# A change to a kernel

A Trainium2 kernel in raw Bass. Each change is traced through the code before it is run; then its result is given, and at the end why.

## The inputs

From the reference program:

~~~python
D_MODEL = 1024
BATCH = 1
SEQ = 256
DEPTH = 2
D_FF = 2816
CONV_K = 4
SSM_EXPAND = 2
SSM_INNER = SSM_EXPAND * D_MODEL
SSM_HEAD_DIM = 64
SSM_HEADS = SSM_INNER // SSM_HEAD_DIM
SSM_GROUPS = 4
SSM_STATE = 128
SSM_CONV_DIM = SSM_INNER + 2 * SSM_GROUPS * SSM_STATE
SSM_CHUNK = 128
DN_HEADS = 8
DN_HEAD_K = 128
DN_HEAD_V = 128
DN_K_DIM = DN_HEADS * DN_HEAD_K
DN_V_DIM = DN_HEADS * DN_HEAD_V
DN_CONV_DIM = 2 * DN_K_DIM + DN_V_DIM
DN_CHUNK = 64
IN_SPLIT_SIZES = (SSM_INNER, SSM_CONV_DIM, SSM_HEADS,
                  DN_CONV_DIM, DN_V_DIM, DN_HEADS, DN_HEADS,
                  D_MODEL, D_MODEL)
IN_DIM = sum(IN_SPLIT_SIZES)
EPS = 1e-6
CHUNK = 64
RET_HEADS = 4
RET_QK_DIM = 256
RET_V_DIM = 512
RET_QK_W = RET_HEADS * RET_QK_DIM
RET_V_W = RET_HEADS * RET_V_DIM
ROPE_THETA = 10000.0
CONV_CH = D_MODEL
CONV_WIDTH = 31
MEM_LEN = 256
X_HEADS = 4
X_HEAD_DIM = D_MODEL // X_HEADS
FFN_DIM = 2816
FFN_CONV_WIDTH = 3
IN_W = sum(IN_SPLITS)
RMS_EPS = 1e-6
def setup_inputs(seed=0):
    out = dict(first_inputs(seed))
    for name, value in second_inputs(seed + 1).items():
        if name != "x":
            out[name + "_2"] = value
    return out
def setup_inputs(seed=0):
    import zlib
    import numpy as np
    out = dict(_drawn_inputs(seed))
    spreads = {}
    factors = {'ssm_norm': 2.739,
     'dn_norm': 4.633,
     'ffn2_norm': 3.786,
     'b_gate_2': 8.0,
     'ret_gn_g_2': 6.023,
     'conv_ln_g_2': 5.057,
     'conv_ln_b_2': 5.543,
     'b_conv_out_2': 3.311,
     'norm_xattn_g_2': 8.0,
     'norm_mem_g_2': 8.0,
     'norm_ffn_g_2': 2.771,
     'ffn_dw_b_2': 4.072,
     'norm_final_g_2': 2.834}
    for name, (base, spread) in spreads.items():
        noise = np.random.default_rng([zlib.crc32(name.encode()), seed]).standard_normal(out[name].shape)
        drawn = base * np.exp(spread * noise) if base else spread * noise
        out[name] = __import__('jax').numpy.asarray(drawn.astype(out[name].dtype))
    for name, factor in factors.items():
        out[name] = (out[name] * factor).astype(out[name].dtype)
    return out
~~~

## The kernel

This version passes the check below. Parts that the changes do not touch are left out, as marked.

~~~python
from contextlib import ExitStack
from itertools import islice
import numpy as np
import concourse.bass as bass
from concourse import mybir
F32 = mybir.dt.float32
I32 = mybir.dt.int32
BF16 = mybir.dt.bfloat16
ACT = mybir.ActivationFunctionType
ALU = mybir.AluOpType
AX = mybir.AxisListType
P = 128
S = 256
NT = S // P
D = 1024
KD = D // P
DEPTH = 2
FF = 2816
KF = FF // P
# ... lines 20 to 40 left out
X_HEADS = 4
# ... lines 42 to 45 left out
    at = 0
# ... lines 47 to 67 left out
        self.order, self.at, self.nth, self.banks = [], {}, {}, banks
# ... lines 69 to 77 left out
    def read(self, *key):
        return self.nth[key]
    def bank(self, *key):
        return self.banks[self.at[key] % len(self.banks)]
def many(L, name, n, reader, first=0):
    return [((L, name, i), reader) for i in range(first, first + n)]
def both(L, name, n):
    return [((L, name, (i, b)), "dve") for i in range(n) for b in range(2)]
HALF = KF // 2
PAIRS = KD // 2
GROUPS = 4
class Sems:
    def __init__(self, ctx, nc):
        self.nc, self.all = nc, []
        def sem(name):
            self.all.append(ctx.enter_context(nc.semaphore(name)))
# ... lines 94 to 112 left out
        self.chain_read_act = sem("chain_read_act")
# ... lines 114 to 122 left out
        self.dve_step = sem("dve_step")
# ... lines 124 to 163 left out
        self.max_ready = sem("max_ready")
# ... lines 165 to 184 left out
    def clear(self):
        first, n = self.all[0].num, len(self.all)
        assert [s.num for s in self.all] == list(range(first, first + n))
        self.nc.gpsimd.sem_clear(range(first, first + n))
# ... lines 189 to 211 left out
        self.e, self.sems, self.banks, self.seen = e, sems, banks, Seen()
SUM_OF = {3: 0, 1: 1, 2: 2, 4: 3}
class Tensor:
    def __init__(self, e, sems, banks, ring, xT, ones, sums, raw, weighted):
        self.e, self.sems, self.banks, self.ring, self.xT, self.ones, self.sums = e, sems, banks, ring, xT, ones, sums
# ... lines 217 to 232 left out
    def open_chain(self, *key):
# ... lines 234 to 237 left out
        if j >= n:
            before, reader = CHAIN.order[j - n]
            if reader == "act":
                self.e.wait_ge(self.sems.chain_read_act, CHAIN.read(*before))
# ... lines 242 to 245 left out
        c, at = divmod(self.used, TILES)
# ... lines 247 to 251 left out
    def chunk(self):
        c, at = divmod(self.used, TILES)
# ... lines 254 to 257 left out
        elif c:
# ... lines 259 to 267 left out
    def product(self, key, acts, norm=None, ready=None):
        bank = self.open_bulk(*key)
        for m in range(2):
            for k in range(KD):
                if norm is not None and m == 0:
                    self.e.wait_ge(self.sems.x_ready, scaled(norm) + k + 1)
                if ready and m == 0:
                    ready(k)
                ins = self.mm(bank[:, m * S:(m + 1) * S], self.tile(), acts[:, k, :], k == 0, k == KD - 1)
        ins.then_inc(self.sems.bulk_done, 1)
    def part(self, key, acts, tiles, half):
        if half == 0:
            self.held = self.open_bulk(*key)
        for k in range(half * tiles // 2, (half + 1) * tiles // 2):
            ins = self.mm(self.held[:, 0:S], self.tile(), acts[:, k, :], k == 0, k == tiles - 1)
        if half:
            ins.then_inc(self.sems.bulk_done, 1)
    def features(self, key, acts, tiles, ready=None):
        bank = self.open_bulk(*key)
        for k in range(tiles):
            if ready:
# ... lines 289 to 295 stand in the diff
        a = lambda i, g: self.whole[:, (i * GROUPS + g) * P:(i * GROUPS + g + 1) * P]
        s = lambda i, g: sums.s[:, f % 2, SUM_OF[i], g * P:(g + 1) * P]
        part = lambda bank, i: bank[:, i * P:(i + 1) * P]
        def product(bank, i, weights, what, fresh, stop):
            for g in at:
                if ready:
                    ready(what, g)
                both = (acts(what, g), weights(g)) if by_token else (weights(g), acts(what, g))
                ins = self.mm(part(bank, i), *both, fresh and g == at[0], stop and g == at[-1])
            return ins
        def summed(n):
            e.wait_ge(sems.sum_by_pool if f in BY_POOL else sems.sum_by_dve, 4 * SUMMED[f] + n)
        def finished(ins):
            if last:
# ... lines 310 to 316 stand in the diff
                product(Y, 1, lambda g: s(1, g), "T1", False, False)
            finished(product(X, 2, lambda g: s(2, g), "T2", False, last))
            product(Y, 2, lambda g: s(3, g), "T3", False, False)
            if not new:
                product(Y, 1, lambda g: s(1, g), "T1", False, False)
            finished(product(Y, 0, lambda g: a(3, g), "T4", False, last))
        else:
            product(Y, 0, lambda g: a(3, g), "T4", first, False)
            summed(2)
            product(Y, 2, lambda g: s(3, g), "T3", False, False)
            summed(3)
            finished(product(X, 2, lambda g: s(2, g), "T2", False, last))
            product(Y, 1, lambda g: s(1, g), "T1", False, False)
            summed(4)
            finished(product(Y, 3, lambda g: s(4, g), "B22", False, last))
    def opening(self, outs, done, n, again=False):
        e, sems = self.e, self.sems
# ... lines 334 to 338 left out
        for at, (m, k) in enumerate(order):
# ... lines 340 to 353 left out
    def by_seven(self, L, name, n, sums, norm=None, by_token=False, opens=True):
        e, sems = self.e, self.sems
        where = by_sums(self.xT, sums.tx)
        made = {"T1": 1, "T2": 2, "T3": 3, "T4": 4}
        def ready(what, g):
            if what in ("B11", "B21"):
                e.wait_ge(sems.x_ready, scaled(norm) + g + 1 + (GROUPS if what == "B21" else 0))
            elif g == 0 and what in made:
                e.wait_ge(sems.tx_by_dve, TOKENS_FROM[L, name] + made[what])
        for i in range(n) if isinstance(n, int) else n:
            X, Y = self.open_bulk(L, name, (i, 0)), self.open_bulk(L, name, (i, 1))
            if opens and norm is not None and i < OPENING[norm]:
                self.opening((X[:, 0:S], Y[:, 0:S]), (True, True), norm, i > 0)
# ... lines 367 to 369 left out
            new = norm is not None and i == (OPENING[norm] if opens else 0)
            self.seven(sums, FAST_FROM[L, name] + i, range(GROUPS), X, Y, lambda what, g: where[what](g), True, True,
                       ready if new else None, new, by_token)
    def feed_out(self, L, name, feed_name, hid):
        e, sems, th = self.e, self.sems, self.sums.th
        r = feed(L, feed_name)
        group = 0
        for j in range(PAIRS):
            X, Y = self.open_bulk(L, name, (j, 0)), self.open_bulk(L, name, (j, 1))
            k = 0
            while k < HALF:
                chunk, at = divmod(group, GROUPS)
                count = min(GROUPS - at, HALF - k)
                k0 = k - at
                where = {"B11": lambda g: hid[:, k0 + g, 0:P], "B21": lambda g: hid[:, HALF + k0 + g, 0:P],
                         "B22": lambda g: hid[:, HALF + k0 + g, P:S], "T1": lambda g: th[0][:, k0 + g, :],
                         "T2": lambda g: th[1][:, k0 + g, :], "T3": lambda g: th[2][:, k0 + g, :],
                         "T4": lambda g: th[3][:, k0 + g, :]}
# ... lines 388 to 397 stand in the diff
        e, sems = self.e, self.sems
        bank = self.open_chain("ss", n)
        tiles = range(KD)
        if n in ADDED:
            e.wait_ge(sems.squares_added, ADDED[n])
            tiles = [0, *range(FOLDED[n], KD)]
        squares = self.weighted if n == CLOSE1 + 1 else self.xT
        for k in tiles:
            if n not in (0, CLOSE1 + 1):
# ... lines 407 to 417 stand in the diff
            ins = self.mm(banks[m][:, 0:S], w[:, i * P:(i + 1) * P], acts[:, k, :], k == 0, k == KD - 1)
            if k == KD - 1:
                ins.then_inc(sems.bulk_done, 1)
        where = by_sums(acts, sums.tx)
        made = {"T1": 1, "T2": 2, "T3": 3, "T4": 4}
        def summed(what, g):
            if g == 0 and what in made:
                e.wait_ge(sems.tx_by_dve, TOKENS_FROM[L, name] + made[what])
        for i in range(1, PAIRS):
            X, Y = self.open_bulk(L, name, (i, 0)), self.open_bulk(L, name, (i, 1))
            self.seven(sums, FAST_FROM[L, name] + i, range(GROUPS), X, Y, lambda what, g: where[what](g), True, True,
                       summed if i == 1 else None, i == 1)
def by_sums(x, tx):
    return {"B11": lambda g: x[:, g, 0:P], "B21": lambda g: x[:, GROUPS + g, 0:P], "B22": lambda g: x[:, GROUPS + g, P:S],
            "T1": lambda g: tx[0][:, g, :], "T2": lambda g: tx[1][:, g, :], "T3": lambda g: tx[2][:, g, :],
            "T4": lambda g: tx[3][:, g, :]}
def stream(e, sems, parts, ring, before):
    c = 0
    for dram, n in parts:
        for i in range(n):
# ... lines 438 to 443 left out
            elif c:
# ... lines 445 to 450 left out
def bulk_jobs():
    spec = []
    for L in range(DEPTH):
        spec += both(L, "ffn1", KF) + both(L, "down1", PAIRS)
        for i in range(12):
            spec += [((L, "xbc_7", (BY_SEVEN.index(i), b)), "dve") for b in range(2)] if i in BY_SEVEN else many(L, "xbc", 1, "act" if i > 1 else "dve", i)
        for i in range(8):
            spec += [((L, "z_7", (Z_SEVEN.index(i), b)), "dve") for b in range(2)] if i in Z_SEVEN else many(L, "z_s", 1, "dve", i)
        for i in range(12):
            spec += [((L, "q_7", (Q_SEVEN.index(i), b)), "dve") for b in range(2)] if i in Q_SEVEN else many(L, "qkv", 1, "act", i)
        spec += both(L, "z_d", 4) + both(L, "gate_s", 3)
        spec += many(L, "branch_s", 1, "dve") + many(L, "gate_d", 4, "act") + many(L, "gate_s", 1, "act", 3) + many(L, "branch_s", 7, "dve", 1)
        spec += both(L, "branch_d", PAIRS) + both(L, "w_out", PAIRS)
        spec += both(L, "ffn2", KF) + both(L, "down2", PAIRS)
    for L in range(DEPTH, 2 * DEPTH):
        spec += both(L, "c_in", 8) + both(L, "q", 4) + both(L, "k", 4) + both(L, "v", 8)
        spec += both(L, "g", 8) + both(L, "gates", 8)
        spec += many(L, "kx", 4, "act") + [((L, "vx", (0, t)), "act") for t in range(NT)]
        spec += many(L, "ret_out", 8, "dve") + [((L, "vx", (1, t)), "act") for t in range(NT)]
        spec += both(L, "conv_out", PAIRS) + both(L, "mix_out", PAIRS)
        spec += both(L, "qx", X_HEADS) + both(L, "xo_out", PAIRS)
        spec += both(L, "up", KF) + both(L, "down", PAIRS)
    return spec
def chain_jobs():
    ss = lambda n: [(("ss", n), "act")]
    spec = ss(0)
    for L in range(DEPTH):
# ... lines 478 to 485 left out
        spec += many(L, "cb", SSM_GROUPS, "dve") + many(L, "seg", 3, "act")
# ... lines 487 to 493 left out
        spec += many(L, "kv_rows", 4, "dve") + [((L, "beta", 0), "dve")]
        spec += many(L, "g_seg", 4, "dve") + many(L, "kk", 4, "dve") + many(L, "kq", 4, "dve")
        spec += many(L, "kv_rows", 4, "dve", 4)
        spec += many(L, "at32", 2, "dve") + [((L, "x32", 0), "act")] + many(L, "tat32", 2, "act")
        spec += many(L, "at64", 2, "dve") + many(L, "tat64", 2, "act")
        spec += many(L, "u0", 2, "act") + many(L, "wt", 2, "act") + many(L, "state", 2, "act") + many(L, "v1", 2, "act")
        spec += many(L, "o", 4, "act") + many(L, "o_norm", 4, "act")
# ... lines 501 to 505 left out
    for L in range(DEPTH, 2 * DEPTH):
        spec += many(L, "scores", 2, "dve")
        for hd in range(RET_HEADS):
            spec += many(L, "ov", 2, "act", 2 * hd)
            if hd + 2 < RET_HEADS:
# ... lines 511 to 518 stand in the diff
CHAIN = Jobs(chain_jobs(), (4, 5, 6, 7))
CHUNKS1 = 33 + 12 + 12 + 8 + 4 + 4 + 4 + 8 + 4 + 4 + 33
CHUNKS2 = 8 + 4 + 4 + 8 + 8 + 8 + 4 + 4 + 8 + 4 + 4 + 4 + 4 + 33
FEEDS = ["ffn1", "ffn2"] * DEPTH + ["up"] * DEPTH
FAST, FAST_FROM, TOKENS_FROM, PARTS_FROM = [], {}, {}, {}
def loads(c):
    return c // RING + (c % RING > 0)
def multiply_fast(L, name, at, chunks, parts, tokens, state=[0, 0], opening=0):
    FAST_FROM[L, name] = len(FAST) - opening
# ... lines 528 to 531 left out
for _L in range(DEPTH):
# ... lines 533 to 535 left out
    multiply_fast(_L, "z_7", _L * CHUNKS1 + 45, Z_SEVEN, len(Z_SEVEN), False)
# ... lines 537 to 543 left out
for _L in range(DEPTH, 2 * DEPTH):
# ... lines 545 to 553 left out
    multiply_fast(_L, "qx", _at + CHUNKS2 - 33 - 2 * PAIRS, X_HEADS, X_HEADS, True, opening=1)
    multiply_fast(_L, "xo_out", _at + CHUNKS2 - 33 - PAIRS, PAIRS, PAIRS, True, opening=1)
    multiply_fast(_L, "up", _at + CHUNKS2 - 33, KF, KF, True, opening=1)
    multiply_fast(_L, "down", _at + CHUNKS2 - KF // 2, KF // 2, PAIRS, False)
BY_POOL = {FAST_FROM[_L, "xbc_7"] + _i for _L in range(DEPTH) for _i in range(len(BY_SEVEN))}
# ... lines 559 to 561 left out
class Seven:
    def __init__(self, arena, s, tx, c, th=None):
# ... lines 564 to 569 left out
        if th is not None:
            self.high = c[:, :, 2 * S + P:]
            self.th = [tiles(th + i * HALF * P, HALF) for i in range(4)]
FAST_AT = 16384
TX_AT = FAST_AT + 2 * 4 * GROUPS * P
TH_AT = TX_AT + 4 * GROUPS * P
C_AT = TH_AT + 4 * HALF * P
assert C_AT + 2 * (3 * S + P) <= 30448
class First:
    def __init__(self, arena, small):
        self.at = 0
# ... lines 581 to 603 left out
        self.seven_z = Seven(arena, 40 * S + 24 * S, 40 * S + 40 * S, sums_at + 4096)
        self.seven_z.part = tmp[:, 0:2 * P].rearrange("p (s n) -> p s n", s=2)
        self.seven_q = Seven(arena, 40 * S + 24 * S, 40 * S + 40 * S, sums_at + 4096)
        self.seven_q.part = self.seven_z.part
# ... lines 608 to 612 left out
        self.at = top
# ... lines 614 to 645 left out
        at = 0
# ... lines 647 to 674 left out
def norm_by_act(a, m, n, gain=None):
    e, sems, seen, bk = a.e, a.sems, a.seen, a.banks
# ... lines 677 to 698 left out
    for i, dst, guard in ([(n + 1, m.rstd, EPS * EPS), (n, m.rstd_closed, EPS)] if n == CLOSE1 else [(n, m.rstd, EPS)]):
        e.wait_ge(sems.chain_done, CHAIN.filled("ss", i))
        e.activation(dst, bk[CHAIN.bank("ss", i)][:, 0:S], ACT.Ln, scale=1.0 / D, bias=guard).then_inc(sems.chain_read_act, 1)
        e.wait_ge(sems.chain_read_act, CHAIN.read("ss", i))
        e.activation(dst, dst, ACT.Exp, scale=-0.5).then_inc(sems.rstd_ready, 1)
        e.wait_ge(sems.rstd_ready, seen.up("rstd_ready"))
def norm_by_dve(v, m, n, gain):
    e, sems = v.e, v.sems
# ... lines 707 to 714 left out
    e, sems = v.e, v.sems
# ... lines 716 to 725 left out
OPENING = {n: 1 + (n == 0) for n in range(CLOSE2)}
# ... lines 727 to 735 left out
    e, sems, seen, bk = v.e, v.sems, v.seen, v.banks
# ... lines 737 to 743 left out
            e.wait_ge(sems.dve_step, seen["dve_step"])
# ... lines 745 to 755 left out
                    e.wait_ge(sems.dve_step, seen["dve_step"])
# ... lines 757 to 763 left out
    e, sems, seen = v.e, v.sems, v.seen
# ... lines 765 to 768 left out
        e.wait_ge(sems.dve_step, seen.up("dve_step"))
# ... lines 770 to 776 left out
def part_by_act(a, seven, L, name, i, before=None):
    e, sems = a.e, a.sems
# ... lines 779 to 784 left out
def opened_by_dve(v, m, L, name, low, high, i=0):
    e, sems, bk = v.e, v.sems, v.banks
# ... lines 787 to 790 left out
    e, sems, bk = v.e, v.sems, v.banks
# ... lines 792 to 795 left out
    e, sems, seen = a.e, a.sems, a.seen
# ... lines 797 to 806 left out
def last_weights_by_dve(v, seven, ring, f):
    e, sems, c = v.e, v.sems, FAST[f]
    w = ring[:, c % RING, :].rearrange("p (i n) -> p i n", i=4)
    s = seven.s[:, f % 2]
    e.wait_ge(sems.sum_by_dve, 4 * SUMMED[f] + 3)
    e.tensor_tensor(s[:, 3, :], w[:, 1, :], s[:, 2, :], ALU.add).then_inc(sems.sum_by_dve, 1)
def weights_by_dve(v, seven, ring, f, last=True):
    e, sems, c = v.e, v.sems, FAST[f]
    w = ring[:, c % RING, :].rearrange("p (i n) -> p i n", i=4)
    s = seven.s[:, f % 2]
    e.wait_ge(sems.w_loaded[c % RING], 16 * loads(c))
    if f >= 2:
        e.wait_ge(sems.w_used, FAST[f - 2] + 1)
    e.tensor_tensor(s[:, 0:2, :], w[:, 2:3, :].to_broadcast([P, 2, GROUPS * P]), w[:, 0:4:3, :], ALU.add).then_inc(sems.sum_by_dve, 2)
    e.wait_ge(sems.sum_by_dve, 4 * SUMMED[f] + 2)
    e.tensor_tensor(s[:, 2, :], s[:, 1, :], w[:, 0, :], ALU.add).then_inc(sems.sum_by_dve, 1)
    if last:
        last_weights_by_dve(v, seven, ring, f)
def weights_by_pool(g, seven, ring, f):
    e, sems, c = g.e, g.sems, FAST[f]
# ... lines 827 to 840 left out
    e, sems = v.e, v.sems
# ... lines 842 to 848 left out
def join(v, seven, L, name, i, high=None, in_place=False, to=None):
    e, sems, seen, bk = v.e, v.sems, v.seen, v.banks
    X, Y = (bk[BULK.bank(L, name, (i, b))].rearrange("p (i n) -> p i n", n=P) for b in range(2))
# ... lines 852 to 856 left out
    e.tensor_tensor(quarter[:, 0:2, 0, :], twice(a), X[:, 1:3, :], ALU.add).then_inc(sems.bulk_read_dve, 1)
    e.wait_ge(sems.bulk_done, BULK.filled(L, name, (i, 1)))
    e.wait_ge(sems.bulk_read_dve, BULK.read(L, name, (i, 0)))
    e.tensor_tensor(quarter[:, 0:2, 1, :], twice(u), Y[:, 1:3, :], ALU.subtract).then_inc(sems.dve_step, 1)
    if in_place:
        high = c[:, 1, :]
    last = (seven.high[:, i % 2] if high is None else high).rearrange("p (t n) -> p t n", n=P)
    e.wait_ge(sems.dve_step, seen.up("dve_step"))
    e.tensor_tensor(last, Y[:, 0:2, :], twice(w), ALU.subtract).then_inc(sems.dve_step, 1)
    seen.up("dve_step")
    e.tensor_tensor(quarter[:, 0, 1, :], quarter[:, 0, 1, :], Y[:, 3, :], ALU.add).then_inc(sems.bulk_read_dve, 1)
def ffn_by_dve(v, L, job, m, ring, opened=False):
    e, sems = v.e, v.sems
# ... lines 870 to 884 left out
def down_by_dve(v, m, L, name, n, scale, ring, ahead=0):
    e, sems, seen = v.e, v.sems, v.seen
# ... lines 887 to 903 left out
                            e.wait_ge(sems.dve_step, seen["dve_step"])
# ... lines 905 to 911 left out
    e, sems, seen = v.e, v.sems, v.seen
# ... lines 913 to 917 left out
        e.wait_ge(sems.dve_step, seen.up("dve_step"))
# ... lines 919 to 922 left out
                e.wait_ge(sems.dve_step, seen.up("dve_step"))
            else:
                ins.then_inc(sems.squares_added, 1)
def feed_by_pool(g, m, L, job):
    e, sems = g.e, g.sems
    r = feed(L, job)
    def hidden(k):
        low, high, th = m.hid[:, k, :], m.hid[:, HALF + k, :], [t[:, k, :] for t in m.seven.th]
        e.wait_ge(sems.hid_ready, KF * r + HALF + k + 1)
# ... lines 932 to 939 left out
def first_act(a, m, m2, L, par):
    e, sems, seen, bk = a.e, a.sems, a.seen, a.banks
# ... lines 942 to 1005 left out
    def z_tanh(i):
        if i in Z_SEVEN:
            nth = Z_SEVEN.index(i)
            part_by_act(a, m.seven_z, L, "z_7", nth)
            e.wait_ge(sems.bulk_read_dve, BULK.read(L, "z_7", (nth, 1)))
# ... lines 1011 to 1020 left out
    def decay(p):
# ... lines 1022 to 1030 left out
        ins.then_inc(sems.chain_read_act, 1)
        e.wait_ge(sems.chain_read_act, CHAIN.read(L, "seg", p))
# ... lines 1033 to 1048 left out
    for p in range(STEPS):
# ... lines 1050 to 1063 left out
        if p in Y_NORM_AT:
            g = Y_NORM_AT.index(p)
            e.wait_ge(sems.chain_done, CHAIN.filled(L, "y_norm", g))
            e.activation(m.rn_s[:, g, :], bk[CHAIN.bank(L, "y_norm", g)][:, 0:S], ACT.Copy).then_inc(sems.chain_read_act, 1)
    e.preload_act_table_set(LN_EXP)
    e.wait_ge(sems.chain_read_act, CHAIN.read(L, "y_norm", SSM_GROUPS - 1))
    e.activation(m.rn_s, m.rn_s, ACT.Ln, scale=1.0 / 512, bias=EPS).then_inc(sems.act_step, 1)
    e.wait_ge(sems.act_step, seen.up("act_step"))
    e.activation(m.rn_s, m.rn_s, ACT.Exp, scale=-0.5).then_inc(sems.rnorm_ready, 1)
# ... lines 1073 to 1077 left out
    seven = m.seven_x
    for name, dst, before in (("z_d", m.z_d, None), ("gate_s", m.gate_s, "z_d")):
# ... lines 1080 to 1106 left out
    def rnorm(name, i, dst, scale, guard):
        e.wait_ge(sems.chain_done, CHAIN.filled(L, name, i))
        b = bk[CHAIN.bank(L, name, i)]
        e.activation(dst, b[:, :], ACT.Ln, scale=scale, bias=guard).then_inc(sems.chain_read_act, 1)
        e.wait_ge(sems.chain_read_act, CHAIN.read(L, name, i))
        e.activation(dst, dst, ACT.Exp, scale=-0.5).then_inc(sems.rnorm_ready, 1)
# ... lines 1113 to 1131 left out
        for hd in range(2 * i, 2 * i + 2):
# ... lines 1133 to 1171 left out
    def negated(name, i, dst, rows, n):
        e.wait_ge(sems.chain_done, CHAIN.filled(L, name, i))
        b = bk[CHAIN.bank(L, name, i)]
        e.activation(dst, b[rows, :].rearrange("p (u n) -> p u n", n=n), ACT.Copy, scale=-1.0).then_inc(sems.chain_read_act, 1)
# ... lines 1176 to 1183 left out
    for name, dst in (("u0", lambda i: m.v_new[:, 4 * i:4 * i + 4, 0, :]), ("wt", lambda i: m.wt[:, 4 * i:4 * i + 4, :]),
                      ("state", lambda i: m.state[:, 4 * i:4 * i + 4, :]), ("v1", lambda i: m.v_new[:, 4 * i:4 * i + 4, 1, :])):
        for i in range(2):
            e.wait_ge(sems.chain_done, CHAIN.filled(L, name, i))
            b = bk[CHAIN.bank(L, name, i)]
            e.activation(dst(i), b.rearrange("p (h n) -> p h n", n=P), ACT.Copy).then_inc(sems.chain_read_act, 1)
    for i in range(4):
        e.wait_ge(sems.chain_done, CHAIN.filled(L, "o", i))
        b = bk[CHAIN.bank(L, "o", i)]
        e.activation(m.qkv[:, 2 * i:2 * i + 2, :], b.rearrange("p (t n) -> p t n", n=S), ACT.Copy).then_inc(sems.chain_read_act, 1)
        e.wait_ge(sems.chain_read_act, CHAIN.read(L, "o", i))
        squares(m.sq_d[:, i, :], m.qkv[:, 2 * i:2 * i + 2, :])
    for i in range(4):
        e.wait_ge(sems.chain_done, CHAIN.filled(L, "o_norm", i))
        e.activation(m.sq_d[:, i, :], bk[CHAIN.bank(L, "o_norm", i)][:, :], ACT.Ln, scale=1.0 / P, bias=P * EPS * EPS).then_inc(sems.chain_read_act, 1)
        e.wait_ge(sems.chain_read_act, CHAIN.read(L, "o_norm", i))
# ... lines 1200 to 1210 left out
    if L == DEPTH - 1:
# ... lines 1212 to 1214 left out
        e.activation(m2.rstd_m, bk[CHAIN.bank("ss_mem", 0)][:, 0:S], ACT.Ln, scale=1.0 / D, bias=EPS).then_inc(sems.chain_read_act, 1)
        e.wait_ge(sems.chain_read_act, CHAIN.read("ss_mem", 0))
        e.activation(m2.rstd_m, m2.rstd_m, ACT.Exp, scale=-0.5).then_inc(sems.mem_rstd, 1)
    seen.check(L)
def first_dve(v, m, m2, L, par, par_next, cst, ring, ones):
    e, sems, seen, bk = v.e, v.sems, v.seen, v.banks
# ... lines 1221 to 1233 left out
    if L:
        last_weights_by_dve(v, m.seven, ring, FAST_FROM[L, "ffn1"] + OPENING[3 * L])
    else:
        opened_by_dve(v, m, L, "ffn1", m.seven.c[:, 0, 0, :], m.seven.high[:, 0], 0)
        weights_by_dve(v, m.seven, ring, FAST_FROM[L, "ffn1"] + OPENING[3 * L])
# ... lines 1239 to 1250 left out
    e.wait_ge(sems.chain_done, CHAIN.filled(L, "small", 0))
# ... lines 1252 to 1255 left out
    e.wait_ge(sems.chain_read_dve, CHAIN.read(L, "small", 0))
# ... lines 1257 to 1264 left out
    e.wait_ge(sems.dve_step, seen.up("dve_step"))
    tt(t(6), t(1), t(6), ALU.subtract).then_inc(sems.dve_step, 1)
    e.wait_ge(sems.dve_step, seen.up("dve_step"))
    tt(t(6), t(6), t(5), ALU.mult).then_inc(sems.dve_step, 1)
    e.wait_ge(sems.dve_step, seen.up("dve_step"))
    stt(t(7), t(0), 0.0, t(6), ALU.max, ALU.add).then_inc(sems.dve_step, 1)
    e.wait_ge(sems.dve_step, seen.up("dve_step"))
    e.wait_ge(sems.small_by_act, upto(L, "small_by_act", 3))
    tt(m.sp, t(7), t(3), ALU.add).then_inc(sems.dve_step, 1)
    e.wait_ge(sems.dve_step, seen.up("dve_step"))
# ... lines 1275 to 1281 left out
    def conv(n):
# ... lines 1283 to 1286 left out
        elif name == "qkv" and i in Q_SEVEN:
# ... lines 1288 to 1295 left out
                    e.wait_ge(sems.dve_step, seen["dve_step"] - 1)
# ... lines 1297 to 1316 left out
        e.wait_ge(sems.dve_step, seen["dve_step"])
        parts = [m.split[:, :, i, :] for i in range(3)]
        for at, of, n in ((0, 0, SSM_HEADS), (SSM_HEADS, ACOL, DN_HEADS)):
            e.tensor_copy(m.eight[:, :, at:at + n], m.acs[:, :, of:of + n]).then_inc(sems.dve_step, 1)
            seen.up("dve_step")
        e.wait_ge(sems.dve_step, seen["dve_step"])
        e.tensor_copy(parts[0], m.eight).then_inc(sems.dve_step, 1)
        e.wait_ge(sems.dve_step, seen.up("dve_step"))
        for at, of, n in ((0, 0, SSM_HEADS), (SSM_HEADS, ACOL, DN_HEADS)):
            tt(parts[2][:, :, at:at + n], m.acs[:, :, of:of + n], parts[0][:, :, at:at + n], ALU.subtract).then_inc(sems.dve_step, 1)
            seen.up("dve_step")
        e.wait_ge(sems.dve_step, seen["dve_step"])
        e.tensor_copy(m.eight, parts[2]).then_inc(sems.dve_step, 1)
        e.wait_ge(sems.dve_step, seen.up("dve_step"))
        e.tensor_copy(parts[1], m.eight).then_inc(sems.dve_step, 1)
        e.wait_ge(sems.dve_step, seen.up("dve_step"))
# ... lines 1333 to 1356 left out
    def gate_z(i):
        dst = m.z_s[:, 2 * i:2 * i + 2, :]
        e.wait_ge(sems.z_tanh, upto(L, "z_tanh", i + 1))
        if i in Z_SEVEN:
            stt(dst, m.z_th[:, i % 2], 1.0, dst, ALU.add, ALU.mult).then_inc(sems.z_gated, 1)
            seen.up("z_gated")
# ... lines 1363 to 1373 stand in the diff
        e.wait_ge(sems.decay_ready, upto(L, "decay_ready", p + 1))
        s = m.seg[:, p % 3]
        tt(s, s, m.cbm[:, p // 4, :].unsqueeze(1).to_broadcast([P, 2, 384]), ALU.mult).then_inc(sems.mix_ready, 1)
        seen.up("mix_ready")
    def y_out(p):
        e.wait_ge(sems.chain_done, CHAIN.filled(L, "y", p))
# ... lines 1380 to 1386 left out
    for p in range(STEPS):
        name, i = BESIDE[p]
        if p == STEPS - 1:
            weights_by_dve(v, m.seven_x, ring, FAST_FROM[L, "z_d"])
        if name == "z_s":
            if i + 1 in Z_SEVEN:
                weights_by_dve(v, m.seven_z, ring, FAST_FROM[L, "z_7"] + Z_SEVEN.index(i + 1))
            if i in Z_SEVEN:
                join(v, m.seven_z, L, "z_7", Z_SEVEN.index(i), in_place=True, to=m.z_s[:, 2 * i:2 * i + 2, :])
        else:
            if i + 1 in Q_SEVEN:
                weights_by_dve(v, m.seven_q, ring, FAST_FROM[L, "q_7"] + Q_SEVEN.index(i + 1))
# ... lines 1399 to 1412 left out
            e.wait_ge(sems.dve_step, seen.up("dve_step"))
# ... lines 1414 to 1428 left out
    f = FAST_FROM[L, "z_d"]
    for i in range(7):
        name = ("z_d", "gate_s")[i // 4]
        if i < 6:
            weights_by_dve(v, m.seven_x, ring, f + i + 1)
# ... lines 1434 to 1441 left out
        elif i < 5:
            gate_zd(i - 1)
        elif i == 5:
# ... lines 1445 to 1464 left out
    e.wait_ge(sems.dve_step, seen.up("dve_step"))
# ... lines 1466 to 1494 left out
    turned, x, part, x_t = m.base
# ... lines 1496 to 1499 left out
    tt(turned, turned, m.beta_b.unsqueeze(1).to_broadcast([P, BASE, BASE]), ALU.mult).then_inc(sems.dve_step, 1)
    e.wait_ge(sems.dve_step, seen.up("dve_step"))
# ... lines 1502 to 1506 left out
        e.wait_ge(sems.dve_step, seen.up("dve_step"))
        tt(x[:, below, 0:cols_], x[:, below, 0:cols_], some, ALU.subtract).then_inc(sems.dve_step, 1)
        e.wait_ge(sems.dve_step, seen.up("dve_step"))
# ... lines 1510 to 1559 left out
            e.wait_ge(sems.dve_step, seen["dve_step"])
            mt = m.seven_d.c[:, i % 2]
            stt(mt, m.gate_d[:, 2 * i:2 * i + 2, :], 1.0, mt, ALU.add, ALU.mult).then_inc(sems.dve_step, 1)
            e.wait_ge(sems.dve_step, seen.up("dve_step"))
# ... lines 1564 to 1588 left out
        e.wait_ge(sems.dve_step, seen.up("dve_step"))
        ts(m.fin_sq, m.fin_sq, EPS, None, ALU.add).then_inc(sems.dve_step, 1)
        e.wait_ge(sems.dve_step, seen.up("dve_step"))
# ... lines 1592 to 1594 left out
    e, sems, seen = g.e, g.sems, g.seen
# ... lines 1596 to 1617 left out
def first_pe(t, m, m2, L, par, cst):
    e, sems = t.e, t.sems
# ... lines 1620 to 1664 left out
            e.matmul(bank[:, 2 * NSM:2 * NSM + 8], const("after"), la[:, 0, ACOL:NSM], start=True, stop=True).then_inc(sems.chain_done, 1)
# ... lines 1666 to 1741 left out
    for name, first in (("kk", 8), ("kq", 0)):
# ... lines 1743 to 1787 left out
    e.wait_ge(sems.chain_read_act, CHAIN.read(L, "x32", 0))
# ... lines 1789 to 1794 left out
    e.wait_ge(sems.chain_read_act, CHAIN.read(L, "tat32", 1))
# ... lines 1796 to 1805 left out
    e.wait_ge(sems.chain_read_act, CHAIN.read(L, "tat64", 1))
# ... lines 1807 to 1815 left out
    e.wait_ge(sems.chain_read_act, CHAIN.read(L, "u0", 1))
    heads("state", lambda hd, out: e.matmul(out, m.k_sc[:, hd, 0, :], m.v_new[:, hd, 0, :], start=True, stop=True))
    beside()
    e.wait_ge(sems.chain_read_act, CHAIN.read(L, "state", 1))
# ... lines 1820 to 1824 left out
    e.wait_ge(sems.chain_read_act, CHAIN.read(L, "v1", 1))
# ... lines 1826 to 1843 left out
    t.plain_and_seven(L, "branch_d", m.qkv, m.seven_d, lambda k: e.wait_ge(sems.o_gated, upto(L, "o_gated", k // 2 + 1)))
    t.plain_and_seven(L, "w_out", m.merged, m.seven, lambda k: e.wait_ge(sems.merge_ready, upto(L, "merge_ready", k // 2 + 1)))
# ... lines 1846 to 1853 left out
class Second:
    def __init__(self, arena, small):
        self.at, self.arena = 0, arena
# ... lines 1857 to 1873 left out
        at = 16 * S
# ... lines 1875 to 1878 left out
        self.p = arena[:, at + 8 * S:at + 16 * S].rearrange("p (h t n) -> p h t n", h=X_HEADS, t=NT)
        at += 16 * S
        self.pT = arena[:, at:at + 8 * S].rearrange("p (h t n) -> p h t n", h=X_HEADS, t=NT)
        self.ox = arena[:, at + 8 * S:at + 16 * S].rearrange("p (t n) -> p t n", n=S)
# ... lines 1883 to 1897 left out
        self.sums = small[:, 32:40]
# ... lines 1899 to 1901 left out
def second_act(a, m, L, par):
    e, sems, seen, bk = a.e, a.sems, a.seen, a.banks
# ... lines 1904 to 1908 left out
    seven = m.seven_x
# ... lines 1910 to 1943 left out
    for i in range(8):
        e.wait_ge(sems.chain_done, CHAIN.filled(L, "ov", i))
        b = bk[CHAIN.bank(L, "ov", i)]
        e.activation(m.o[:, 2 * i:2 * i + 2, :], pair(b), ACT.Copy).then_inc(sems.chain_read_act, 1)
    for hd in range(RET_HEADS):
        e.wait_ge(sems.chain_read_act, CHAIN.read(L, "ov", 2 * hd + 1))
# ... lines 1950 to 1955 left out
    def rnorm(name, i, slot, n):
        e.wait_ge(sems.chain_done, CHAIN.filled(L, name, i))
        b = bk[CHAIN.bank(L, name, i)]
        e.activation(m.rn[:, slot, :], b[:, 0:S], ACT.Ln, scale=1.0 / n, bias=LN_EPS).then_inc(sems.chain_read_act, 1)
        e.wait_ge(sems.chain_read_act, CHAIN.read(L, name, i))
# ... lines 1961 to 1967 left out
    for hd in range(RET_HEADS):
# ... lines 1969 to 1983 left out
    def exps(hd):
        b = bk[CHAIN.bank(L, "xs", hd)]
        e.wait_ge(sems.max_ready, upto(L, "max_ready", hd + 1))
        for t in range(NT):
            n = NT * hd + t
            ins = e.activation(m.p[:, hd, t, :], b[:, t * S:(t + 1) * S], ACT.Exp, scale=1.0 / 16,
                               bias=m.mx[:, n:n + 1], accum_out=m.sums[:, n:n + 1])
        ins.then_inc(sems.chain_read_act, 1)
    def turned(hd):
        e.wait_ge(sems.chain_done, CHAIN.filled(L, "pt", hd))
        e.activation(m.pT[:, hd], pair(bk[CHAIN.bank(L, "pt", hd)]), ACT.Copy).then_inc(sems.chain_read_act, 1)
    def attended(hd):
# ... lines 1996 to 2013 stand in the diff
    def gate_in(i):
        if i:
            part_by_act(a, m.seven, L, "up", i)
        e.wait_ge(sems.bulk_read_dve, BULK.read(L, "up", (i, 1)))
        if i >= 3:
# ... lines 2019 to 2032 left out
def second_dve(v, m, L, par, cst, ring):
    e, sems, seen, bk = v.e, v.sems, v.seen, v.banks
# ... lines 2035 to 2040 left out
    weights_by_dve(v, m.seven_x, ring, FAST_FROM[L, "c_in"] + OPENING[3 * L + 1], last=False)
# ... lines 2042 to 2046 left out
    last_weights_by_dve(v, m.seven_x, ring, FAST_FROM[L, "c_in"] + OPENING[3 * L + 1])
# ... lines 2048 to 2073 left out
        e.wait_ge(sems.dve_step, seen.up("dve_step"))
        tt(m.c_pad[:, i, XPAD:], m.th[:, i % 2, :], m.seven_x.c[:, i % 2, 0, :], ALU.mult).then_inc(sems.dve_step, 1)
        seen.up("dve_step")
    f = FAST_FROM[L, "c_in"]
# ... lines 2078 to 2082 left out
    for i in range(n, 8):
        weights_by_dve(v, m.seven_x, ring, f + i + 1)
        e.wait_ge(sems.dve_step, seen["dve_step"])
# ... lines 2086 to 2090 left out
    for n in range(8):
        name, i, dst = ("q", "k")[n // 4], n % 4, (m.q, m.k)[n // 4]
        weights_by_dve(v, m.seven_x, ring, f + 8 + n + 1)
        if n < 2:
            e.wait_ge(sems.dve_step, seen["dve_step"])
        join(v, m.seven_x, L, name, i, in_place=True)
# ... lines 2097 to 2102 left out
        e.wait_ge(sems.dve_step, seen["dve_step"])
# ... lines 2104 to 2106 left out
        e.wait_ge(sems.dve_step, seen.up("dve_step"))
# ... lines 2108 to 2115 left out
        e.wait_ge(sems.dve_step, seen.up("dve_step"))
        ts(mean, mean, 1.0 / 512, None, ALU.mult).then_inc(sems.dve_step, 1)
        e.wait_ge(sems.dve_step, seen.up("dve_step"))
# ... lines 2119 to 2128 left out
    f = FAST_FROM[L, "v"]
    for i in range(24):
        name = ("v", "g", "gates")[i // 8]
        if i < 23:
            weights_by_dve(v, m.seven_x, ring, f + i + 1)
# ... lines 2134 to 2142 left out
        elif i == 8:
# ... lines 2144 to 2152 left out
    for hd in range(RET_HEADS):
# ... lines 2154 to 2156 left out
        e.wait_ge(sems.dve_step, seen.up("dve_step"))
# ... lines 2158 to 2174 left out
        e.wait_ge(sems.dve_step, seen.up("dve_step"))
# ... lines 2176 to 2185 left out
    weights_by_dve(v, m.seven_x, ring, FAST_FROM[L, "conv_out"] + 1)
    e.wait_ge(sems.features_ready, upto(L, "features_ready", 8))
    e.wait_ge(sems.dve_step, seen["dve_step"])
    sums_by_dve(v, m.c, m.seven_x, TOKENS_FROM[L, "conv_out"])
    for i in range(PAIRS):
        if i:
            if i + 1 < PAIRS:
                weights_by_dve(v, m.seven_x, ring, FAST_FROM[L, "conv_out"] + i + 1)
            join(v, m.seven_x, L, "conv_out", i, in_place=True)
            e.wait_ge(sems.bulk_read_dve, BULK.read(L, "conv_out", (i, 1)))
            e.wait_ge(sems.dve_step, seen["dve_step"])
# ... lines 2197 to 2207 left out
            e.wait_ge(sems.dve_step, seen["dve_step"])
# ... lines 2209 to 2215 left out
    weights_by_dve(v, m.seven_x, ring, FAST_FROM[L, "mix_out"] + 1)
    e.wait_ge(sems.h_closed, KD)
    residual_by_dve(v, m, m.seven_x, L, "mix_out", 3 * L + 2, 0.5, ring)
    weights_by_dve(v, m.seven, ring, FAST_FROM[L, "qx"] + 1, last=False)
    norm_by_dve(v, m, 3 * L + 2, cols("xattn_norm", 8))
    last_weights_by_dve(v, m.seven, ring, FAST_FROM[L, "qx"] + 1)
    tokens_by_dve(v, m, m.seven, 3 * L + 2, TOKENS_FROM[L, "qx"])
    opened_by_dve(v, m, L, "qx", m.qx[:, 0, :], m.qx[:, 1, :])
    def scaled_probs(hd):
        e.wait_ge(sems.chain_read_act, CHAIN.read(L, "xs", hd))
        sums = m.sums[:, NT * hd:NT * hd + NT]
        e.reciprocal(sums, sums).then_inc(sems.dve_step, 1)
        e.wait_ge(sems.dve_step, seen.up("dve_step"))
        for t in range(NT):
            ts(m.p[:, hd, t, :], m.p[:, hd, t, :], sums[:, t:t + 1], None, ALU.mult).then_inc(sems.probs_ready, 1)
            seen.up("probs_ready")
    def maximum(hd):
        e.wait_ge(sems.chain_done, CHAIN.filled(L, "xs", hd))
        b = bk[CHAIN.bank(L, "xs", hd)]
        mx = m.mx[:, NT * hd:NT * hd + NT]
        e.tensor_reduce(mx, pair(b), AX.X, ALU.max).then_inc(sems.dve_step, 1)
        e.wait_ge(sems.dve_step, seen.up("dve_step"))
        ts(mx, mx, -1.0 / 16, None, ALU.mult).then_inc(sems.max_ready, 1)
        seen.up("max_ready")
    for i in range(1, X_HEADS):
# ... lines 2241 to 2251 stand in the diff
    sums_by_dve(v, m.ox, m.seven, TOKENS_FROM[L, "xo_out"])
    residual_by_dve(v, m, m.seven, L, "xo_out", 3 * L + 3, 1.0, ring)
    weights_by_dve(v, m.seven, ring, FAST_FROM[L, "up"] + 1, last=False)
    norm_by_dve(v, m, 3 * L + 3, cols("ffn_norm", 8))
    last_weights_by_dve(v, m.seven, ring, FAST_FROM[L, "up"] + 1)
# ... lines 2257 to 2263 left out
        e.wait_ge(sems.dve_step, seen.up("dve_step"))
# ... lines 2265 to 2269 left out
    for i in range(KF):
        if i:
            weights_by_dve(v, m.seven, ring, FAST_FROM[L, "up"] + i + 1)
# ... lines 2273 to 2278 left out
    weights_by_dve(v, m.seven, ring, FAST_FROM[L, "down"] + 1, last=False)
    gated(KF - 1)
    last_weights_by_dve(v, m.seven, ring, FAST_FROM[L, "down"] + 1)
# ... lines 2282 to 2288 left out
def second_pool(g, m, L):
    e, sems, seen = g.e, g.sems, g.seen
# ... lines 2291 to 2293 left out
    def last(x):
        e.tensor_tensor(x[:, 0, :], x[:, 0, :], x[:, 1, :], ALU.add).then_inc(sems.squares_summed, 1)
        seen.up("squares_summed")
    for hd in range(RET_HEADS):
# ... lines 2298 to 2300 left out
        last(x)
# ... lines 2302 to 2305 left out
    last(m.sq_c)
    seen.check(L)
def second_pe(t, m, L, cst):
    e, sems = t.e, t.sems
    ident, ones = cst[:, K0["ident"]:K0["ident"] + P], cst[:, K0["ones"]:K0["ones"] + P]
    xT = m.xT
    def by_token(name, acts, n, between=None):
        out = [t.open_bulk(L, name, (n, tt)) for tt in range(NT)]
        for half in range(2):
            if half and between:
                between()
            w = t.chunk().rearrange("p (k n) -> p k n", k=4)
            for kk in range(4):
                k = 4 * half + kk
                for tt in range(NT):
                    ins = t.mm(out[tt][:, :], acts[:, k, tt * P:(tt + 1) * P], w[:, kk, :], k == 0, k == KD - 1)
# ... lines 2322 to 2326 left out
    t.by_seven(L, "v", 8, m.seven_x, by_token=True)
# ... lines 2328 to 2337 left out
    def sums(name, i, src):
# ... lines 2339 to 2343 left out
    for hd in range(RET_HEADS):
# ... lines 2345 to 2359 left out
    for hd in range(RET_HEADS):
        e.wait_ge(sems.squares_summed, upto(L, "squares_summed", hd + 1))
        sums("var", hd, m.sq_o[:, 4 * hd, :])
    by_token("vx", m.memx, 0)
    e.wait_ge(sems.normed, upto(L, "normed", RET_HEADS))
    for i in range(8):
        t.features((L, "ret_out", i), m.o, 2 * KD)
        if i == C_MEAN_AT:
            e.wait_ge(sems.squares_summed, upto(L, "squares_summed", RET_HEADS + 1))
            sums("c_mean", 0, m.sq_c[:, 0, :])
# ... lines 2370 to 2373 left out
    by_token("vx", m.memx, 1, c_var)
    e.wait_ge(sems.features_ready, upto(L, "features_ready", 8))
    t.plain_and_seven(L, "conv_out", m.c, m.seven_x, lambda k: None)
    t.plain_and_seven(L, "mix_out", m.merged, m.seven_x, lambda k: e.wait_ge(sems.merge_ready, upto(L, "merge_ready", k // 2 + 1)))
    def products(hd):
        bank = t.open_chain(L, "xs", hd)
        e.wait_ge(sems.bulk_read_dve, BULK.read(L, "qx", (hd, 1)))
        for tt in range(NT):
            for j in range(2):
                ins = e.matmul(bank[:, tt * S:(tt + 1) * S], m.qx[:, 2 * hd + j, tt * P:(tt + 1) * P],
                               m.kx[:, 2 * hd + j, :], start=(j == 0), stop=(j == 1))
        ins.then_inc(sems.chain_done, 1)
    def turned(hd):
        bank = t.open_chain(L, "pt", hd)
        e.wait_ge(sems.probs_ready, upto(L, "probs_ready", NT * (hd + 1)))
        for mt in range(NT):
            for tt in range(NT):
                ins = e.transpose(bank[:, (mt * NT + tt) * P:(mt * NT + tt + 1) * P],
                                  m.p[:, hd, tt, mt * P:(mt + 1) * P], ident)
        ins.then_inc(sems.chain_done, 1)
    def attended(hd):
        bank = t.open_chain(L, "xo", hd)
        e.wait_ge(sems.chain_read_act, CHAIN.read(L, "pt", hd))
        for kk in range(2):
            for mt in range(NT):
                f = (2 * hd + kk) * P
                ins = e.matmul(bank[:, kk * S:(kk + 1) * S], m.vx[:, mt, f:f + P], m.pT[:, hd, mt, :],
                               start=(mt == 0), stop=(mt == NT - 1))
        ins.then_inc(sems.chain_done, 1)
    t.by_seven(L, "qx", (0, 1), m.seven, 3 * L + 2)
# ... lines 2404 to 2420 stand in the diff
        t.square_sums(CLOSE2)
def rotary_by_act(a, m):
    e, sems = a.e, a.sems
    e.wait_ge(sems.angles_ready, 1)
    e.activation(m.sin, m.sin, ACT.Sin)
    e.wait_ge(sems.angles_ready, 2)
    e.activation(m.cos, m.cos, ACT.Sin).then_inc(sems.rotary_ready, 1)
def rotary_by_dve(v, m, cst):
    e, sems, seen = v.e, v.sems, v.seen
# ... lines 2430 to 2433 left out
    first = 6.28125
    second = float(np.round((2 * np.pi - first) * 2 ** 20) / 2 ** 20)
    third = 2 * np.pi - first - second
    e.wait_ge(sems.pos_loaded, 16)
    e.tensor_copy(ang, m.pos).then_inc(sems.dve_step, 1)
    e.wait_ge(sems.dve_step, seen.up("dve_step"))
    ts(ang, ang, cst[:, K0["inv_freq"]:K0["inv_freq"] + 1], None, ALU.mult).then_inc(sems.dve_step, 1)
    e.wait_ge(sems.dve_step, seen.up("dve_step"))
# ... lines 2442 to 2445 left out
    for part in (first, second, third):
# ... lines 2447 to 2459 left out
def program(nc, hT_d, memT_d, pos_d, p1, w1, p2, w2, cst_d, dmask_d, outT):
    with ExitStack() as ctx:
# ... lines 2462 to 2477 left out
        sums = Seven(arena, FAST_AT, TX_AT, C_AT, TH_AT)
# ... lines 2479 to 2482 left out
        for m in (m1, m2):
            m.hT, m.xT, m.rstd, m.seven, m.raw = hT, xT, rstd, sums, raw
# ... lines 2485 to 2487 left out
        with nc.Block() as block:
# ... lines 2489 to 2551 left out
            def _(e):
                t = Tensor(e, sems, banks, ring, xT, ones, sums, raw, m1.weighted)
# ... lines 2554 to 2637 left out
def kernel(**inputs):
# ... lines 2639 to 2641 left out
    first = [pack_first(a, l) for l in range(DEPTH)]
# ... lines 2643 to 2656 left out
~~~

## The check

Each version is built for the chip and then run in the instruction-level simulator with its race detector on. The run must end, and the outputs must be finite and agree with the reference within bounds. A version can fail by a data race, a semaphore race, a deadlock, NaN or inf, wrong values, a read of memory that it has not written, or a refusal by the build. The simulator fills memory that was never written with NaN and refuses most reads of bytes that still belong to an earlier tile.

## Change 1, to the kernel above

~~~diff
--- before.py
+++ after.py
@@ -289,7 +289,7 @@
                 ready(k)
             ins = self.mm(bank[:, 0:S], self.tile(), acts[:, k, :], k == 0, k == tiles - 1)
         ins.then_inc(self.sems.bulk_done, 1)
-    def seven(self, sums, f, at, X, Y, acts, first, last, ready=None, new=False, by_token=False):
+    def seven(self, sums, f, at, X, Y, acts, first, last, ready=None, new=False, by_token=False, sums_first=True):
         e, sems = self.e, self.sems
         if at[0] == 0:
             self.whole = self.chunk()
@@ -310,7 +310,7 @@
                 ins.then_inc(sems.bulk_done, 1)
         product(X, 0, lambda g: a(0, g), "B11", first, False)
         product(X, 1, lambda g: a(1, g), "B21", False, False)
-        if ready:
+        if ready and sums_first:
             summed(4)
             product(Y, 3, lambda g: s(4, g), "B22", first, False)
             if new:
@@ -388,10 +388,10 @@
                 def ready(what, g):
                     if what == "B21":
                         e.wait_ge(sems.hid_ready, KF * r + HALF + k0 + g + 1)
-                    elif what == "T2":
+                    elif what in ("T2", "T4"):
                         e.wait_ge(sems.th_ready, HALF * r + k0 + g + 1)
                 self.seven(self.sums, FAST_FROM[L, name] + chunk, range(at, at + count), X, Y, lambda what, g: where[what](g),
-                           k == 0, k + count == HALF, None if j else ready)
+                           k == 0, k + count == HALF, None if j else ready, sums_first=k + count == HALF)
                 k += count
                 group += count
     def square_sums(self, n):
@@ -407,11 +407,13 @@
                 e.wait_ge(sems.h_squared, squared(n) + k + 1)
             ins = e.matmul(bank[:, 0:S], self.ones, squares[:, k, :], start=(k == 0), stop=(k == tiles[-1]))
         ins.then_inc(sems.chain_done, 1)
-    def plain_and_seven(self, L, name, acts, sums, ready):
+    def plain_and_seven(self, L, name, acts, sums, ready, between=None):
         e, sems = self.e, self.sems
         banks = [self.open_bulk(L, name, (0, b)) for b in range(2)]
         w = self.chunk()
         for m, k in [(m, k) for m in range(2) for k in range(KD - 2)] + [(m, k) for m in range(2) for k in range(KD - 2, KD)]:
+            if between and (m, k) == (0, KD - 2):
+                between()
             if m == 0:
                 ready(k)
             i = m * KD + k
@@ -511,8 +513,8 @@
                 spec += [((L, "scores", hd + 2), "dve")]
         spec += many(L, "var", 4, "act") + [((L, "c_mean", 0), "dve"), ((L, "c_var", 0), "act")]
         spec += ss(3 * L + 2)
-        spec += many(L, "xs", 4, "act") + many(L, "pt", 3, "act") + many(L, "xo", 2, "act")
-        spec += many(L, "pt", 1, "act", 3) + many(L, "xo", 2, "act", 2)
+        spec += many(L, "xs", 3, "act") + many(L, "pt", 3, "act") + many(L, "xo", 3, "act")
+        spec += many(L, "xs", 1, "act", 3) + many(L, "pt", 1, "act", 3) + many(L, "xo", 1, "act", 3)
         spec += ss(3 * L + 3) + ss(3 * L + 4)
     return spec
 BULK = Jobs(bulk_jobs(), (0, 1, 2, 3))
@@ -1363,11 +1365,12 @@
         else:
             b = bk[BULK.bank(L, "z_s", i)]
             stt(dst, m.z_th[:, i % 2], 1.0, b.rearrange("p (t n) -> p t n", n=S), ALU.add, ALU.mult).then_inc(sems.bulk_read_dve, 1)
-    weights_by_dve(v, m.seven_z, ring, FAST_FROM[L, "z_7"])
+    weights_by_dve(v, m.seven_z, ring, FAST_FROM[L, "z_7"], last=False)
     for g in range(SSM_GROUPS):
         e.wait_ge(sems.chain_done, CHAIN.filled(L, "cb", g))
         b = bk[CHAIN.bank(L, "cb", g)]
         tt(m.cbm[:, g, :], b[:, 0:384], const("causal", 384), ALU.mult).then_inc(sems.chain_read_dve, 1)
+    last_weights_by_dve(v, m.seven_z, ring, FAST_FROM[L, "z_7"])
     gate_z(0)
     e.wait_ge(sems.chain_read_dve, CHAIN.read(L, "cb", SSM_GROUPS - 1))
     def mix(p):
@@ -1996,18 +1999,18 @@
         e.wait_ge(sems.chain_done, CHAIN.filled(L, "xo", hd))
         e.activation(m.ox[:, 2 * hd:2 * hd + 2, :], pair(bk[CHAIN.bank(L, "xo", hd)]), ACT.Copy).then_inc(sems.chain_read_act, 1)
     part_by_act(a, m.seven, L, "qx", 1)
+    exps(0)
     part_by_act(a, m.seven, L, "qx", 2)
-    exps(0)
+    exps(1)
+    exps(2)
     part_by_act(a, m.seven, L, "qx", 3)
-    for hd in range(1, X_HEADS):
-        exps(hd)
     for hd in range(3):
         turned(hd)
-    for hd in range(2):
+    for hd in range(3):
         attended(hd)
+    exps(3)
     turned(3)
-    for hd in range(2, X_HEADS):
-        attended(hd)
+    attended(3)
     norm_by_act(a, m, 3 * L + 3, par[:, C2["ffn_norm"]:C2["ffn_norm"] + KD])
     e.preload_act_table_set(SILU_TANH)
     r = feed(L, "up")
@@ -2241,11 +2244,14 @@
         if i + 1 < X_HEADS:
             weights_by_dve(v, m.seven, ring, FAST_FROM[L, "qx"] + i + 1)
         join(v, m.seven, L, "qx", i, in_place=True, to=m.qx[:, 2 * i:2 * i + 2, :])
-        maximum(i - 1)
-        if i > 1:
-            scaled_probs(i - 2)
+        if i < X_HEADS - 1:
+            maximum(i - 1)
+        if i == X_HEADS - 2:
+            scaled_probs(0)
+            maximum(i)
+            scaled_probs(1)
+            scaled_probs(2)
     maximum(X_HEADS - 1)
-    scaled_probs(X_HEADS - 2)
     scaled_probs(X_HEADS - 1)
     weights_by_dve(v, m.seven, ring, FAST_FROM[L, "xo_out"] + 1)
     e.wait_ge(sems.chain_read_act, CHAIN.read(L, "xo", X_HEADS - 1))
@@ -2404,17 +2410,17 @@
     products(0)
     t.by_seven(L, "qx", (2,), m.seven)
     products(1)
+    products(2)
     t.by_seven(L, "qx", (3,), m.seven)
-    products(2)
-    products(3)
     for hd in range(3):
         turned(hd)
-    for hd in range(2):
+    for hd in range(3):
         attended(hd)
-    turned(3)
-    for hd in range(2, X_HEADS):
-        attended(hd)
-    t.plain_and_seven(L, "xo_out", m.ox, m.seven, lambda k: e.wait_ge(sems.chain_read_act, CHAIN.read(L, "xo", k // 2)))
+    products(3)
+    def last_head():
+        turned(3)
+        attended(3)
+    t.plain_and_seven(L, "xo_out", m.ox, m.seven, lambda k: e.wait_ge(sems.chain_read_act, CHAIN.read(L, "xo", k // 2)), last_head)
     t.by_seven(L, "up", KF, t.sums, 3 * L + 3)
     t.feed_out(L, "down", "up", m.hid)
     if L == 2 * DEPTH - 1:
~~~

### Trace

1. The hunks, in the diff's order.
 - `seven` gains `sums_first=True`, and its branch test becomes `if ready and sums_first`. It touches bulk banks X and Y, `sums.s` and the sum semaphores.
 - `feed_out`: `ready` also waits `th_ready` for T4, and `sums_first` is true only for the last chunk of a pair.
 - `plain_and_seven` gains `between`, called at (m, k) = (0, KD-2) = (0, 6).
 - `chain_jobs`: the attention entries become xs0-2, pt0-2, xo0-2, xs3, pt3, xo3 (banks 4 to 7).
 - `first_dve`: the fourth sum of the first `z_7` chunk moves behind the four `cb` products.
 - `second_act`: exps, turned and attended are reordered.
 - `second_dve`: maximum and scaled_probs are reordered around the joins.
 - `second_pe`: products(2) moves ahead of qx 3, products(3) behind attended(2), and head 3 into `between`.

2. `feed_out`, trips. HALF = 11 and GROUPS = 4. For j = 0, k = 0 gives at 0, count 4; k = 4 gives at 0, count 4; k = 8 gives count 3 and k + count = 11. So chunks 0 and 1 of pair 0 take the else branch and chunk 2 the old branch. For j = 1, group 11 gives chunk 2, at 3, count 1. There `ready` is None, so the else branch runs as before, sharing chunk 2 with pair 0.

3. Are start flags and accumulation still right with mixed branches? In chunk 0, X starts with B11 and `first` True, at g == at[0] only. Y starts with T4, `product(Y, 0, ..., "T4", first, False)`. That first matmul clears the bank's bits, so quarters 2, 1 and 3 are overwritten on their first write; the Trainium skill's PSUM page states this overwrite where the bit is clear. In chunk 2 `first` is False, so B22 into Y does not clear anything. X finishes on T2 and Y on T4, one `bulk_done` each, since `last` is True there only. Closed.

4. Are the operands of the else branch awaited? B22 reads `hid[:, HALF + k0 + g, P:S]`, whose tile B21 awaited through `hid_ready`. T4 now waits `HALF * r + k0 + g + 1` for each g. T3, T2 and T1 come after all g of T4, and T2 waits again. In the old branch T3, T1 and T4 relied on T2's wait alone, so one count stands for all four th tiles. The Pool lines that increment it are left out. For the sums, SUM_OF puts s(3) at 0, s(1) at 1, s(2) at 2 and s(4) at 3. `summed(2)` precedes T3, `summed(3)` precedes T2, T1 needs 2, and `summed(4)` precedes B22. `weights_by_dve` increments by 2, 1, 1 in that slot order. Closed.

5. Could T4 first in the else branch deadlock? Chunk 0 needs th 1 to 4, thus hid tiles 11 to 14; chunk 1 needs hid 15 to 18. In the second program `gated(KF - 1)` comes after the weights of down+1, whose `w_used` wait names FAST[f-2], an `up` chunk. Nothing on DVE before those hidden tiles waits on a down chunk. down+2 waits for chunk 0 to be used, which needs only those tiles. No cycle.

6. `z_7`: `weights_by_dve(..., last=False)` leaves counts 1 to 3, then four `cb` products, then `last_weights_by_dve`, which waits `4 * SUMMED[f] + 3` and makes 4. No other sum is written between, so the count order holds. The question is whether PE needs count 4 before it computes `cb`. The PE lines are left out. On the DVE side, `gate_z(0)` precedes the join loop, so z_s 0 must be a plain product and the first `z_7` product is a STEPS-loop matter. CHAIN places `cb` ahead of `seg`, whose first entries feed that loop. The printed lines show no cycle. w stays readable: the DVE reads the ring slot later, and the refill guard is in left-out lines of `stream`; a guard on this chunk's use by PE cannot pass early, as B22 needs count 4.

7. CHAIN order against issue order. PE: products 0, 1, 2; turned 0-2; attended 0-2; products 3; turned 3; attended 3. This equals the spec. ACT increments `chain_read_act` as exps 0, 1, 2; turned 0-2; attended 0-2; exps 3; turned 3; attended 3, also the spec's order. The number of entries stays 12, so later entries keep bank and count.

8. Bank reuse four back: pt0 follows ss, pt1 xs0, pt2 xs1, xo0 xs2, xo1 pt0, xo2 pt1, xs3 pt2, pt3 xo0, xo3 xo1, next ss xo2. All these readers are ACT. For xs the DVE also reads, in `maximum`; `exps` waits `max_ready`, so the awaited ACT read implies the DVE read. For xs3, `open_chain` waits for pt2's read, which ACT performs before its own exps(3). No collision and no self-wait.

9. Joint run of the three engines.
 - ACT part 1; DVE join 1, maximum 0 (xs0 issued by PE before qx 2); ACT exps 0, part 2.
 - PE qx 2 needs the weights of qx+2, done on DVE before join 1. PE products(1) needs join 1.
 - DVE i = 2: weights qx+3, join 2 (needs part 2, behind exps 0 only), maximum 1, scaled_probs 0, which needs exps 0.
 - `maximum(2)` waits xs2; PE products(2) waits `BULK.read(L, "qx", (2, 1))`, the end of join 2, already issued. It stands ahead of qx 3, so qx 3 is not required.
 - ACT exps 1 needs max 2; exps 2 needs max 3. DVE scaled_probs 1 and 2 wait for these and go on.
 - PE qx 3 has its sums from i = 2. ACT part 3, DVE join 3.

10. Tail. PE turned 0-2 need probs_ready 2, 4, 6, all made at i = 2. ACT turned and attended 0-2 follow. PE products(3) needs join 3 and pt2's read. DVE maximum 3 gets xs3, ACT exps 3 follows attended 2, DVE scaled_probs 3 raises probs_ready to 8. Meanwhile PE is in the `xo_out` plain part: k = 0 to 5 waits xo0, xo1, xo2, all issued before. At (0, 6) `between` issues turned 3 (probs 8) and attended 3 (pt3 read), and only then `ready(6)` waits xo3. DVE after scaled_probs 3 takes weights of xo_out+1, waiting on qx+2 being used; then waits xo3. No cycle.

11. Does `between` disturb ring or open groups? It uses `e.matmul` and `e.transpose` into chain banks 4 to 7, not `self.tile` or `self.chunk`, while the open groups sit in two of bulk banks 0 to 3. The m = 1 tiles for k = 0 to 5 follow m = 0's waits, and m = 1, k = 6 and 7 follow `ready(6)` and `ready(7)`. Closed.

12. Buffers. `p` at 8S, `pT` at 16S and `ox` at 24S beyond `at` are disjoint slices. exps(1) and exps(2) now write `p` during the qx phase; exps(0) already wrote a part of it there. Each head's p, mx and sums slices are its own. products(2) reads qx after the last instruction of join 2, on an in-order engine. The `c` part slot for i = 3 is guarded in left-out lines, but DVE join 1 precedes maximum 1, hence exps 1 and part 3. Closed.

13. Weighing: no fault was found. The riskiest new access is the DVE's `maximum(2)` inside trip i = 2, closed by products(2) standing before `t.by_seven(L, "qx", (3,), m.seven)`. What remains open is the unseen PE order of `cb` against the first `z_7` product. The forecast is a pass.

Verdict before the run: it passes the check (chance of passing: 84 in 100).

### Result

The version passed the check. It also gave the right result on a Trainium2 chip.

## Why change 1 passed

A near version failed with a data race:

~~~text
RaceCondition: Single-core race (core 0)
READ(small) without proper synchronization with prior op WRITE(small) which is Activation instruction #1152, but this READ is only synchronized with Activation instructions through #1151.
Prior Instruction I-3332 : ACT Activation wait:S[max_ready]>=4 out=[dt.float32@arena_set+11776:[[37632, 128], [1, 256]], dt.float32@small_set+38:[[912, 128], [1, 1]]] in=[dt.float32@bank4_set:[[512, 128], [1, 256]], dt.float32@small_set+30:[[912, 128], [1, 1]], 0.0625, 0] func=ActivationFunctionType.Exp 
[cut]
~~~

From that version to this one (the hunks that bear on the fault; 4 others are left out):

~~~diff
--- before.py
+++ after.py
@@ -514,6 +514,6 @@
         spec += many(L, "var", 4, "act") + [((L, "c_mean", 0), "dve"), ((L, "c_var", 0), "act")]
         spec += ss(3 * L + 2)
-        spec += many(L, "xs", 3, "act") + many(L, "pt", 3, "act") + many(L, "xs", 1, "act", 3)
-        spec += many(L, "xo", 3, "act") + many(L, "pt", 1, "act", 3) + many(L, "xo", 1, "act", 3)
+        spec += many(L, "xs", 3, "act") + many(L, "pt", 3, "act") + many(L, "xo", 3, "act")
+        spec += many(L, "xs", 1, "act", 3) + many(L, "pt", 1, "act", 3) + many(L, "xo", 1, "act", 3)
         spec += ss(3 * L + 3) + ss(3 * L + 4)
     return spec
@@ -2006,8 +2007,7 @@
     for hd in range(3):
         turned(hd)
-    attended(0)
+    for hd in range(3):
+        attended(hd)
     exps(3)
-    attended(1)
-    attended(2)
     turned(3)
     attended(3)
@@ -2415,7 +2415,7 @@
     for hd in range(3):
         turned(hd)
-    products(3)
     for hd in range(3):
         attended(hd)
+    products(3)
     def last_head():
         turned(3)
~~~

The order of increments on `chain_read_act` is where this could most easily have broken. `scaled_probs(3)` waits `CHAIN.read(L, "xs", 3)`, a count derived from `chain_jobs`, so ACT must increment in the listed order. Here the list runs xs0-2, pt0-2, xo0-2, xs3, pt3, xo3, and ACT runs exps 0-2, turned 0-2, attended 0-2, `exps(3)`, `turned(3)`, `attended(3)`. Both put xs3 tenth of twelve, and PE fills the banks in that order too.

In the near version the list put xs3 seventh, before the xo entries, and PE called `products(3)` there, but ACT ran `attended(0)` before `exps(3)`. The seventh increment therefore came from `attended(0)`, and the DVE wait could pass before `exps(3)` had written the sums.

The message fits. Its ACT write has `wait:S[max_ready]>=4` and `small_set+38`; `self.sums = small[:, 32:40]` gives head 3 columns 38 and 39. The read is synchronized only through #1151, likely `attended(0)`, while the write is #1152. The reader is cut; likely it is `e.reciprocal(sums, sums)`.

The rule comes from the code: a count names an entry only if the reader engine increments in the order listed. The chip's right result is reported; the near version on a chip is not run.

The trace in hindsight. Step 7 decided it: it compares PE issue, ACT increments and the list entry by entry, and the order agrees. Step 10 then places `scaled_probs(3)` behind `exps(3)`. Step 13 names `maximum(2)` as the riskiest access, whereas the near version broke at the sums of head 3, which step 7 had closed. The reuse four entries back in step 8 and the twelve entries recount correctly.

Step 6 rested on left-out PE lines and an inference about z_s 0; step 4 on left-out Pool lines; step 12 partly on the left-out guard of the `c` slot. The pass settles the open doubt over `cb` against the first `z_7` product for the simulator, and the chip's right result agrees for its run.

To carry over. When a change reorders jobs whose semaphore counts come from a list such as `chain_jobs`, write out the reader engine's increments and check that each entry has the same place in both, since a wait on a count can otherwise be met by a different job.
